# A change to a kernel

A Trainium2 kernel in Tile. Each change is traced through the code before it is run; then its result is given, and at the end why.

## The inputs

From the reference program:

~~~python
D_MODEL = 1024
BATCH = 1
SEQ = 256
DEPTH = 2
GRID_W = 64
CTX_LEN = 256
D_FF = 2816
N_MOD = 9
N_BRANCH = 3
FOURIER_GROUPS = 4
FOURIER_CH = 64
RET_HEADS = 6
RET_QK = 32
RET_V = 64
RET_CHUNK = 128
DIFF_HEADS = 6
DIFF_QK = 32
DIFF_V = 64
Q_BLOCK = 128
ROPE_BASE = 10000.0
EPS = 1e-6
F_W = FOURIER_GROUPS * FOURIER_CH
RET_QW = RET_HEADS * RET_QK
RET_VW = RET_HEADS * RET_V
DIFF_QW = DIFF_HEADS * 2 * DIFF_QK
DIFF_VW = DIFF_HEADS * DIFF_V
D_IN = F_W + 2 * RET_QW + 2 * RET_VW + 2 * DIFF_QW + DIFF_VW + N_BRANCH * D_MODEL
kernel_name = "hybrid_fourier_retention_diffattn_dit"
_drawn_inputs = setup_inputs
def setup_inputs(seed: int = 0) -> dict:
    key = jax.random.key(seed)
    ks = jax.random.split(key, 20)
    f32 = jnp.float32
    def nrm(k, shape, scale):
        return jax.random.normal(k, shape, f32) * scale
    base_logit = jnp.log(2.0 ** (5.0 + jnp.arange(RET_HEADS, dtype=f32)) - 1.0)
    return {
        "x": nrm(ks[0], (BATCH, SEQ, D_MODEL), 1.0),
        "c": nrm(ks[1], (BATCH, D_MODEL), 1.0),
        "ctx": nrm(ks[2], (BATCH, CTX_LEN, D_MODEL), 1.0),
        "c_ctx": nrm(ks[3], (D_MODEL,), 1.0),
        "w_ada": nrm(ks[4], (DEPTH, D_MODEL, N_MOD * D_MODEL), 0.5 * D_MODEL ** -0.5),
        "b_ada": nrm(ks[5], (DEPTH, N_MOD * D_MODEL), 0.02),
        "norm_g": 1.0 + nrm(ks[6], (DEPTH, 3, D_MODEL), 0.02),
        "ffn_w1": nrm(ks[7], (DEPTH, 2, D_MODEL, D_FF), D_MODEL ** -0.5),
        "ffn_w3": nrm(ks[8], (DEPTH, 2, D_MODEL, D_FF), D_MODEL ** -0.5),
        "ffn_w2": nrm(ks[9], (DEPTH, 2, D_FF, D_MODEL), D_FF ** -0.5),
        "w_in": nrm(ks[10], (DEPTH, D_MODEL, D_IN), D_MODEL ** -0.5),
        "ret_decay_logit": base_logit + nrm(ks[11], (DEPTH, 2, RET_HEADS), 0.01),
        "diff_lambda": nrm(ks[12], (DEPTH, 4, DIFF_QK), 0.1),
        "diff_subln": 1.0 + nrm(ks[13], (DEPTH, DIFF_V), 0.02),
        "w_branch_f": nrm(ks[14], (DEPTH, F_W, D_MODEL), F_W ** -0.5),
        "w_branch_r": nrm(ks[15], (DEPTH, RET_VW, D_MODEL), RET_VW ** -0.5),
        "w_branch_d": nrm(ks[16], (DEPTH, DIFF_VW, D_MODEL), DIFF_VW ** -0.5),
        "w_out": nrm(ks[17], (DEPTH, D_MODEL, D_MODEL), D_MODEL ** -0.5),
        "final_g": 1.0 + nrm(ks[18], (D_MODEL,), 0.02),
    }
def setup_inputs(seed=0):
    import zlib
    import numpy as np
    out = dict(_drawn_inputs(seed))
    spreads = {}
    factors = {'norm_g': 5.538, 'diff_subln': 26.972, 'final_g': 8.547}
    for name, (base, spread) in spreads.items():
        noise = np.random.default_rng([zlib.crc32(name.encode()), seed]).standard_normal(out[name].shape)
        drawn = base * np.exp(spread * noise) if base else spread * noise
        out[name] = jnp.asarray(drawn.astype(out[name].dtype))
    for name, factor in factors.items():
        out[name] = (out[name] * factor).astype(out[name].dtype)
    return out
~~~

## The kernel

This version passes the check below. Parts that the changes do not touch are left out, as marked.

~~~python
import math
from contextlib import ExitStack, contextmanager
from itertools import zip_longest
import numpy as np
import concourse.bass as bass
import concourse.tile as tile
from concourse import mybir
from concourse._compat import with_exitstack
F32 = mybir.dt.float32
F32R = mybir.dt.float32r
AF = mybir.ActivationFunctionType
ALU = mybir.AluOpType
AX = mybir.AxisListType
P = 128
D = 1024
KD = D // P
L = 256
NTOK = 2 * L
DEPTH = 2
DFF = 2816
KF = DFF // P
# ... lines 22 to 28 left out
O_F, O_RQ, O_RK, O_RV, O_RG, O_DQ, O_DK, O_DV, O_GT = 0, 256, 448, 640, 1024, 1408, 1792, 2176, 2560
def _constants():
# ... lines 31 to 33 left out
    def swap(half):
        m = np.zeros((P, P), f32)
        for p in range(P):
            m[p ^ half, p] = 1.0
# ... lines 38 to 61 left out
    th = 2 * np.pi * ((t[:, None] * t[None, :]) % L) / L
    nrm = 1.0 / math.sqrt(L * 64)
    cl = np.stack([np.cos(th) * nrm, -np.sin(th) * nrm], 1)
    out["k_dftl"] = np.ascontiguousarray(cl.reshape(2, P, 2, L).transpose(1, 0, 2, 3)).astype(f32)
    return out
@with_exitstack
def dit_kernel(ctx: ExitStack, tc: tile.TileContext, I: dict, out: bass.AP):
    nc = tc.nc
    v, s, te, gp, sy = nc.vector, nc.scalar, nc.tensor, nc.gpsimd, nc.sync
    const = ctx.enter_context(tc.tile_pool(name="const", bufs=1))
    sm = ctx.enter_context(tc.tile_pool(name="sm", bufs=2))
    wr = ctx.enter_context(tc.tile_pool(name="wr", bufs=5))
    wh = ctx.enter_context(tc.tile_pool(name="wh", bufs=4))
    ctx.enter_context(tc.tile_pool(name="pad", bufs=1)).tile([P, 8], F32, name="pad")
    xp = ctx.enter_context(tc.tile_pool(name="xp", bufs=1, side="right"))
    hp = ctx.enter_context(tc.tile_pool(name="hp", bufs=1, side="right"))
    tz = ctx.enter_context(tc.tile_pool(name="tz", bufs=1, side="right"))
    sp = ctx.enter_context(tc.tile_pool(name="sp", bufs=1, side="right"))
    hp.tile([P, 16], F32, name="pad")
    ps = ctx.enter_context(tc.tile_pool(name="ps", bufs=2, space=bass.MemoryType.PSUM))
    def zone(i, dt=F32):
        return tz.tile([P, 3 * D], dt, tag=f"t{i}", name=f"zone{i}")
    def half_zone(i, dt=F32):
        return sp.tile([P, 3 * NTOK], dt, tag=f"v{i}", name=f"half{i}")
    def weight_places(n):
        z = [zone(i, F32R).rearrange("p (a k n) -> p a k n", a=3, k=4) for i in range(2)]
        if n == 2:
            return [(z[0][:, 0], z[0][:, 1]), (z[1][:, 0], z[1][:, 1])]
        return [(z[0][:, i], z[1][:, i]) for i in range(n)]
    def psum(name):
# ... lines 92 to 94 left out
    def cload(name, shape):
        t = const.tile(shape, F32, name=name)
        sy.dma_start(t, I[name])
        return t
    xin = ExitStack()
    xi = xin.enter_context(tc.tile_pool(name="xin", bufs=1))
# ... lines 101 to 106 left out
    def load_tokens(t):
        sy.dma_start(xr[t], I["x" if t < 2 else "ctx"][0, (t % 2) * P:(t % 2 + 1) * P, :])
# ... lines 109 to 111 left out
    sy.dma_start(rows[0:8], I["c"].rearrange("b (k p) -> (b k) p", p=P))
    sy.dma_start(rows[8:16], I["c_ctx"].rearrange("(k p) -> k p", p=P))
    load_tokens(1)
    sy.dma_start(rows[16:64], I["norm_g"].rearrange("l n (k p) -> (l n k) p", p=P))
    sy.dma_start(rows[64:72], I["final_g"].rearrange("(k p) -> k p", p=P))
# ... lines 117 to 127 left out
    X = [xp.tile([P, KD, NTOK], F32, tag="x", name="xT")]
    dram = ctx.enter_context(tc.tile_pool(name="dram", bufs=1, space=bass.MemoryType.DRAM))
# ... lines 130 to 138 left out
    gmod = [const.tile([P, 3, KD, 2], F32, name=f"gmod{l}") for l in range(DEPTH)]
    def load_bias(l):
        br = sm.tile([P, L], F32, tag="sq", name=f"brow{l}")[0:72, 0:P]
        sy.dma_start(br, I["b_ada"][l].rearrange("(k p) -> k p", p=P))
# ... lines 143 to 147 left out
    def modulated(l, m):
        if m % 3 == 1:
            n = m // 3
            v.scalar_tensor_tensor(amod[l][:, n], modT[l][:, m], 1.0, ng[:, l, n].unsqueeze(2).to_broadcast([P, KD, 2]),
                                   op0=ALU.add, op1=ALU.mult)
        if m in (2, 5, 8):
            v.tensor_scalar_mul(gmod[l][:, (2, 8, 5).index(m)], modT[l][:, m], 0.5)
    def ada_first(q, c32):
        ws = []
        for k in range(0, KD, 2):
            ws.append(last_wada if q == 3 and k == KD - 2 else
                      xi.tile([P, 2, 2, L], F32, tag="wada", name="wada", bufs=15))
            for m in range(2):
                sy.dma_start(ws[-1][:, :, m], rowsof(I["w_ada"][0], k, 2, m * D + q * L, L))
# ... lines 162 to 175 left out
        v.tensor_tensor(modT[0][:, 0:2, k2], pa[:, 1, 0:P].rearrange("p (m b r) -> p m b r", m=2, b=2)[:, :, :, 0:2],
                        biasT[0][:, 0:16].rearrange("p (m k) -> p m k", m=2)[:, :, k2].unsqueeze(3)
                        .to_broadcast([P, 2, 2, 2]), ALU.add)
# ... lines 179 to 181 left out
    def ada(l, m, pool):
        acc = pool.tile([P, 2, D], F32, tag="aacc", name="aacc")
        for k in range(KD):
            w = wr.tile([P, D], F32, tag="wr", name="wada")
            sy.dma_start(w, I["w_ada"][l, k * P:(k + 1) * P, m * D:(m + 1) * D])
            for t in range(2):
                if k == 0:
                    v.tensor_scalar_mul(acc[:, t], w, cs[:, k, t:t + 1])
                else:
                    v.scalar_tensor_tensor(acc[:, t], w, cs[:, k, t:t + 1], acc[:, t], op0=ALU.mult, op1=ALU.add)
            yield
        pa = psum_bg(f"pa{l}_{m}")
# ... lines 194 to 200 left out
        v.tensor_tensor(modT[l][:, m].rearrange("p (h b) t -> p h b t", h=2),
                        pa[:, 1, :].rearrange("p (b h t r) -> p h b t r", b=4, h=2, t=2)[:, :, :, :, 0],
                        biasT[l][:, 8 * m:8 * m + 8].rearrange("p (h b) -> p h b", h=2).unsqueeze(3)
                        .to_broadcast([P, 2, 4, 2]), ALU.add)
# ... lines 205 to 214 left out
    def weave(main, fill, share):
        due = 0.0
        live = True
        for _ in main:
# ... lines 219 to 222 left out
        for _ in fill:
            pass
    def load_raw(srcs, nk, n):
        raw = wr.tile([P, nk, n], F32, tag="wr", name="wraw")
        o = 0
        for src in srcs:
            wd = src.shape[-1]
            sy.dma_start(raw[:, :, o:o + wd], src)
            o += wd
        return raw
    def split(srcs, nk, n, own=None, eng=v):
        raw = load_raw(srcs, nk, n) if isinstance(srcs, list) else srcs
        if own:
            hi, lo = own[0][:, 0:nk], own[1][:, 0:nk]
        else:
            hi = wh.tile([P, nk, n], F32R, tag="whi", name="whi")
            lo = wh.tile([P, nk, n], F32R, tag="wlo", name="wlo")
        split_act(hi, lo, raw, eng)
        return hi, lo
    def rowsof(w, k0, nk, c0, n):
        return w[k0 * P:(k0 + nk) * P, c0:c0 + n].rearrange("(k p) n -> p k n", p=P)
    def mm3(o, wt, k, c0, x, start, stop):
        hi, lo = wt
        xh, xl = x
        a, b = hi[:, k, c0:c0 + P], lo[:, k, c0:c0 + P]
# ... lines 248 to 250 left out
    def split_act(hi, lo, src, eng=v):
        s.copy(hi, src)
        eng.tensor_tensor(lo, src, hi.bitcast(F32), ALU.subtract)
    def rsqrt(y, t, ms):
        s.activation(y, ms, AF.Abs_reciprocal_sqrt, bias=eps)
        v.scalar_tensor_tensor(t, ms, EPS, y, op0=ALU.add, op1=ALU.mult)
        v.scalar_tensor_tensor(t, t, -0.5, y, op0=ALU.mult, op1=ALU.mult)
        v.scalar_tensor_tensor(y, t, 1.5, y, op0=ALU.add, op1=ALU.mult)
    class Stats:
        def __init__(self, name):
            self.name, self.n, self.more = name, [0, 0], []
            self.acc = sm.tile([P, NTOK], F32, tag="acc", name=f"acc_{name}", bufs=1)
        def add(self, k, t, apart=False):
# ... lines 264 to 266 left out
            else:
                sq = sm.tile([P, L], F32, tag="sq", name="sq")
                s.activation(sq, X[0][:, k, c], AF.Square)
                if apart:
                    self.more.append(sq)
                else:
                    v.tensor_tensor(self.acc[:, c], self.acc[:, c], sq, ALU.add)
            self.n[t] += 1
        def close(self, t):
            c = slice(t * L, (t + 1) * L)
            assert self.n[t] == KD
            ms = psum_bg(f"ms_{self.name}{t}")[:, 0, 0:L]
            te.matmul(ms, ones, self.acc[:, c], start=True, stop=not self.more)
            for sq in self.more:
                te.matmul(ms, ones, sq, start=False, stop=True)
            tmp = sm.tile([P, L], F32, tag="sq", name="rtmp")
            rsqrt(self.acc[:, c], tmp, ms)
# ... lines 284 to 293 stand in the diff
            v.tensor_tensor(h, X[0][:, k, c], st.acc[:, c], ALU.mult)
        def parts(self, tks, quick=False):
            l, n = self.l, self.n
            for t, k in tks:
                h, a, b = self.raw[t, k], amod[l][:, n, k, t:t + 1], modT[l][:, 3 * n, k, t:t + 1]
                if quick:
                    v.tensor_scalar(h, h, a, b, op0=ALU.mult, op1=ALU.add)
                else:
                    s.activation(h, h, AF.Identity, scale=a, bias=b)
            for t, k in tks:
                hi = self.hi[:, k, t * L:(t + 1) * L]
                if quick:
                    v.tensor_copy(hi, self.raw[t, k])
                else:
                    self.last_act = s.copy(hi, self.raw[t, k])
            for t, k in tks:
                c = slice(t * L, (t + 1) * L)
                self.last_dve = v.tensor_tensor(self.lo[:, k, c], self.raw.pop((t, k)), self.hi[:, k, c].bitcast(F32),
                                                ALU.subtract)
        @contextmanager
        def done(self):
            with tc.issue_after(self.last_act.ins), tc.issue_after(self.last_dve.ins):
                yield
    class Entry(Norm):
        def __init__(self, name, l, n, nt, weights, accs, early=False):
            super().__init__(name, l, n, nt)
            self.weights, self.gets, self.accs, self.early = weights, accs, [], early
        def prepare(self, pool):
            self.places()
            self.chunks = self.weights()
# ... lines 324 to 328 left out
        def unscaled(self, k):
            h = sm.tile([P, L], F32, tag="h", name="h", bufs=4)
            v.tensor_scalar_mul(h, X[0][:, k, 0:L], amod[self.l][:, self.n, k, 0:1])
            split_act(self.xh[:, k, 0:L], self.xl[:, k, 0:L], h)
        def finish(self, st):
            self.cols = sm.tile([P, 2, 2], F32, tag="cols", name="cols", bufs=1)
            for i, acc in enumerate(self.accs):
                v.tensor_copy(self.cols[:, i], acc[:, :, L])
                v.tensor_tensor(X[0][:, 2 * i:2 * i + 2, L:], acc[:, :, 0:L],
                                st.acc[:, 0:L].unsqueeze(1).to_broadcast([P, 2, L]), ALU.mult)
        def gated(self, gt):
            for m in range(2):
                s.activation(gt[:, m], X[0][:, m, L:], AF.Silu, bias=self.cols[:, 0, m:m + 1])
            for m in range(2):
                v.scalar_tensor_tensor(gt[:, m], X[0][:, 2 + m, L:], self.cols[:, 1, m:m + 1], gt[:, m],
                                       op0=ALU.add, op1=ALU.mult)
        def product(self, t, k):
            c = slice(t * L, (t + 1) * L)
            hi, lo = self.hi, self.lo
            if self.early:
                c, hi, lo = slice(0, L + 2), self.xh, self.xl
            if not self.accs:
                self.accs = [get(name) for get, name, _ in self.gets]
            for acc, chunks, (_, _, tiles) in zip(self.accs, self.chunks, self.gets):
                wt, k0, _ = chunks[k // 4]
                for m in range(tiles):
                    mm3(acc[:, m, c], wt, k - k0, m * P, (hi[:, k, c], lo[:, k, c]), k == 0, k == KD - 1)
    class Output:
        def prepare(self, pool):
            self.xg = hp.tile([P, KD, L], F32, tag="hhi", name="xg")
            self.out = hp.tile([P, 2, D], F32, tag="hlo", name="ot")
            for k in range(KD - 2):
                self.scale(k)
        def scale(self, k):
            v.tensor_scalar_mul(self.xg[:, k], X[0][:, k, 0:L], fg[:, k:k + 1])
        def finish(self, st):
            pts = psum("pout"), psum_bg("pout")
            def turn(ks):
                for k in ks:
                    for t in range(2):
                        te.transpose(pts[t][:, k // 4, (k % 4) * P:(k % 4 + 1) * P], self.xg[:, k, t * P:(t + 1) * P], ident)
            turn(range(KD - 2))
            for k in range(KD - 2, KD):
                self.scale(k)
            ms = psum("ms_out")[:, :, 0:1]
            for t in range(2):
                te.matmul(ms[:, t], st.acc[:, t * P:(t + 1) * P], ones[:, 0:1], start=True, stop=False)
            sq, = st.more
            for t in range(2):
                te.matmul(ms[:, t], sq[:, t * P:(t + 1) * P], ones[:, 0:1], start=False, stop=True)
            turn((KD - 2, KD - 1))
            r = sm.tile([P, 2, 2], F32, tag="r", name="r", bufs=1)
            rsqrt(r[:, :, 0:1], r[:, :, 1:2], ms)
            for b in range(2):
                for t in range(2):
                    o = self.out[:, t, b * 512:(b + 1) * 512]
                    if t == 0:
                        s.activation(o, pts[t][:, b], AF.Copy, scale=r[:, t, 0:1])
                    else:
                        v.tensor_scalar_mul(o, pts[t][:, b], r[:, t, 0:1])
                    sy.dma_start(out[0, t * P:(t + 1) * P, b * 512:(b + 1) * 512], o)
    def handover(product, residual, streams, st, entry):
# ... lines 391 to 415 left out
        with tc.manual_schedule(engines={eng.PE, eng.DVE, eng.Activation}):
# ... lines 417 to 420 left out
            for i, g in enumerate(groups):
# ... lines 422 to 431 left out
                if i == 2:
                    st.close(1)
            for tk in groups[-1]:
                entry.product(*tk)
    def residual(gate, d, t, acc):
        c = slice(t * L, (t + 1) * L)
        v.scalar_tensor_tensor(X[0][:, d, c], acc, gate[:, d, t:t + 1], X[0][:, d, c],
                               op0=ALU.mult, op1=ALU.add)
    def product(acc, chunks, x, nt):
        last = chunks[-1][1] + chunks[-1][2] - 1
        for wt, k0, n in chunks:
            for k in range(n):
                for m in range(2):
                    mm3(acc[:, m, 0:nt], wt, k, m * P, (x[0][:, k0 + k, 0:nt], x[1][:, k0 + k, 0:nt]),
                        k0 + k == 0, k0 + k == last)
    def run(gen):
        for _ in gen:
            pass
    def load(w, kt, c0, r0=0, places=None):
        return [(split([rowsof(w, r0 + k, min(4, kt - k), c0, 2 * P)], min(4, kt - k), 2 * P,
                       places and places[k // 4]), k, min(4, kt - k))
                for k in range(0, kt, 4)]
    def to_residual(w, kt, x, nt, gate, st, pool, places, r0=0, entry=None):
        for cg in range(4):
            if st is not None and cg == 3:
                chunks = load(w, kt, cg * 2 * P, r0, places(-(-kt // 4)))
                entry.prepare(pool)
                accs = {}
                def prod(t, d, a=0, b=KF):
                    c = slice(t * L, (t + 1) * L)
                    if a == 0:
                        accs[t, d] = (psum, psum_bg)[d]("py")[:, 0, 0:L]
                    for wt, k0, n in chunks:
                        for k in range(max(a - k0, 0), min(b - k0, n)):
                            mm3(accs[t, d], wt, k, d * P, (x[0][:, k0 + k, c], x[1][:, k0 + k, c]),
                                k0 + k == 0, k0 + k == kt - 1)
                def res(t, d):
                    residual(gate, 2 * cg + d, t, accs[t, d])
                    st.add(2 * cg + d, t, apart=(nt == L and d == 1))
                handover(prod, res, nt // L, st, entry)
            else:
                acc = psum("py")
                for k in range(0, kt, 4):
                    n = min(4, kt - k)
                    wt = split([rowsof(w, r0 + k, n, cg * 2 * P, 2 * P)], n, 2 * P)
                    for i in range(n):
                        for m in range(2):
                            mm3(acc[:, m, 0:nt], wt, i, m * P, (x[0][:, k + i, 0:nt], x[1][:, k + i, 0:nt]),
                                k + i == 0, k + i == kt - 1)
                    yield
                for t in range(nt // L):
                    for d in range(2):
                        residual(gate, 2 * cg + d, t, acc[:, d, t * L:(t + 1) * L])
                        if st is not None:
                            st.add(2 * cg + d, t)
    def ffn_entry(l, f, nt):
        return Entry(f"f{l}{f}", l, 2 * f, nt, lambda: [load(w[l, f], KD, 0) for w in (I["ffn_w1"], I["ffn_w3"])],
                     [(psum, "p1", 2), (psum_bg, "p3", 2)], early=(nt == L))
    class Forms:
        def __init__(self, norm, fp):
            hi, lo = norm.hi, norm.lo
            q = [[(x[:, 4 * c:4 * c + 4, 0:L], x[:, 4 * c:4 * c + 4, L:]) for x in (hi, lo)] for c in range(2)]
# ... lines 494 to 497 left out
            t.append(fp.tile([P, 2, D], F32, tag="aacc", name="ft")[:, 0].rearrange("p (k n) -> p k n", k=4))
            def whole(o, a, b):
                v.tensor_tensor(o, a.bitcast(F32), b.bitcast(F32), ALU.add)
# ... lines 501 to 511 left out
            self.fourth = lambda: split_act(h12, l12, t[0])
            self.b11, self.b21, self.b22, self.t4 = (h11, l11), (h21, l21), (h22, l22), (h12, l12)
            self.t1, self.t2, self.t3 = ((z[0][:, i], z[1][:, i]) for i in range(3))
            self.n = 0
        def places(self):
            if self.n == 0:
                self.half = [half_zone(i) for i in range(2)]
                self.w1 = sp.tile([P, NTOK], F32, tag="w1", name="w1")
            return [x[:, 2 * NTOK:] for x in self.half] + [self.w1]
# ... lines 521 to 534 stand in the diff
            for k in range(4):
                for m in range(2):
                    om, cm = o[:, m * L:(m + 1) * L], slice(m * P, (m + 1) * P)
                    for n, (wt, xt) in enumerate(((whi, x[0]), (whi, x[1]), (wlo, x[0]))):
                        te.matmul(om, wt[:, k, cm], xt[:, k], start=(first and k == m == n == 0),
                                  stop=(k == 3 and m == 1 and n == 2), skip_group_check=True)
# ... lines 541 to 547 stand in the diff
        v.tensor_tensor(s2, s1, a11, ALU.add)
        part(b, s2, fm.t2)
        s.copy(w1, b)
# ... lines 551 to 557 stand in the diff
        part(c, s4, fm.b22)
        v.tensor_tensor(w1, c, w1, ALU.add)
        g1, g2 = gt[:, :, 0:L], gt[:, :, L:]
        q1, p5, w1, b3 = (x.rearrange("p (m n) -> p m n", m=2) for x in (q1, p5, w1, b))
        s.activation(g1, q1, AF.Silu)
        s.activation(g2, w1, AF.Silu)
        v.scalar_tensor_tensor(g2, p5, -1.0, g2, op0=ALU.mult, op1=ALU.mult)
        part(b, raw(wb, 1), fm.t4)
        v.scalar_tensor_tensor(g1, b3, -1.0, g1, op0=ALU.mult, op1=ALU.mult)
    def ffn(l, f, nt, norm, mods, then):
        hhi, hlo = norm.hi, norm.lo
        w1, w3, w2 = I["ffn_w1"][l, f], I["ffn_w3"][l, f], I["ffn_w2"][l, f]
        st = Stats(f"f{l}{f}")
        both = nt == NTOK
# ... lines 572 to 578 stand in the diff
                due[0] -= n
                with norm.done():
                    background(n)
            def weights(n):
# ... lines 583 to 607 stand in the diff
                        norm.gated(gt)
                    else:
                        s.activation(gt, p1[:, :, 0:nt], AF.Silu)
                        v.tensor_tensor(gt, gt, p3[:, :, 0:nt], ALU.mult)
                    split_act(ghi[:, j, 0:nt], glo[:, j, 0:nt], gt)
                    if both and g == 1:
                        with norm.done():
# ... lines 615 to 623 stand in the diff
    def load_mixer_consts():
        mixer_consts.update(perm=cload("k_perm", [P, 2, P]), rope=cload("k_rope", [P, 4, L]),
                            dist=cload("k_dist", [P, 384]))
    lgs, lams, slns = [], [], []
    def mixer_scalars(l):
        z = sm.tile([P, 12], F32, tag="z", name="z", bufs=1)
        sy.dma_start(z, I["ret_decay_logit"][l].rearrange("a h -> (a h)").unsqueeze(0).to_broadcast([P, 12]))
        e = sm.tile([P, 12], F32, tag="z1", name="z1", bufs=1)
        v.tensor_scalar_mul(e, z, -1.0)
        v.tensor_tensor(e, e, z, ALU.min)
        s.activation(e, e, AF.Exp)
        r = sm.tile([P, 12], F32, tag="z2", name="z2", bufs=1)
# ... lines 636 to 638 left out
        r2 = sm.tile([P, 12], F32, tag="z3", name="z3", bufs=1)
        v.tensor_tensor(r2, r, r, ALU.mult)
        q = sm.tile([P, 12], F32, tag="z4", name="z4", bufs=1)
# ... lines 642 to 648 left out
        v.scalar_tensor_tensor(lg[:, 0], q, -2.0, z, op0=ALU.mult, op1=ALU.add)
# ... lines 650 to 652 left out
        lv = sm.tile([P, 4, QK], F32, tag="lv", name="lv", bufs=1)
        sy.dma_start(lv, I["diff_lambda"][l].rearrange("a d -> (a d)").unsqueeze(0).to_broadcast([P, 4 * QK]))
        pr = sm.tile([P, 2, QK], F32, tag="lvp", name="lvp", bufs=1)
        v.tensor_tensor(pr, lv[:, 0:4:2], lv[:, 1:4:2], ALU.mult)
        ls = sm.tile([P, 2], F32, tag="lvs", name="lvs", bufs=1)
# ... lines 658 to 665 left out
        for i in range(2):
            sy.dma_start(sl[64 * i:64 * i + 64], I["diff_subln"][l].unsqueeze(1))
        v.tensor_scalar_mul(sl, sl, 1.0 - lam_init)
        slns.append(sl)
    def in_weights(l, segs, c):
        runs = []
        for sg in segs:
            for c0, wd in sg:
                if runs and runs[-1][0] + runs[-1][1] == c0:
                    runs[-1][1] += wd
                else:
                    runs.append([c0, wd])
        return split([rowsof(I["w_in"][l], 4 * c, 4, c0, wd) for c0, wd in runs], 4, sum(wd for _, wd in runs))
    def mixer_entry(l):
        first = [[(O_RQ, P)], [(O_RK, P)]], [[(O_RQ + P, 64), (O_RK + P, 64)], [(O_DK, P)]]
        return Entry(f"m{l}", l, 1, NTOK, lambda: [[(in_weights(l, sg, c), 4 * c, 4) for c in range(2)] for sg in first],
                     [(psum, "pj", 2), (psum, "pj", 2)])
    def mixer(l, nq, entry, mods, then):
        nt = NTOK
# ... lines 685 to 687 left out
        hhi, hlo = entry.hi, entry.lo
        win = I["w_in"][l]
        st = Stats(f"m{l}")
        shared = nq > L
        def hx(k, n):
            return hhi[:, k, 0:n], hlo[:, k, 0:n]
# ... lines 694 to 711 left out
        with tc.tile_pool(name=f"mx{l}", bufs=1) as mp:
# ... lines 713 to 717 left out
            pending[:] = [ada(*m, mp) for m in mods]
            def tick(n=1):
                with entry.done():
                    background(n)
            mixed = [None, mp.tile([P, 4, nq], F32, name=f"mixB{l}") if shared else X[0][:, 0:4, L:NTOK]]
            ml = ExitStack()
            mq = ml.enter_context(tc.tile_pool(name=f"mq{l}", bufs=1))
            mt = ml.enter_context(tc.tile_pool(name=f"mt{l}", bufs=2))
            def roped(dst, a, n, which, parts):
                rt = mt.tile([P, 2, L], F32, tag="rt", name="rt")
                raw, t1 = rt[:, 0], rt[:, 1]
                s.copy(raw, a[:, 0:L])
# ... lines 730 to 732 left out
                def rotate():
                    pp = psum_bg("pp")
                    te.matmul(pp[:, 0, 0:L], perm[:, which], raw, start=True, stop=True)
                    v.tensor_tensor(t1, raw, rope[:, 2 * which], ALU.mult)
                    v.tensor_tensor(raw, pp[:, 0, 0:L], rope[:, 2 * which + 1], ALU.mult)
                    for t, (p0, p1) in zip(dst, parts):
                        v.tensor_tensor(t[0:p1 - p0, 0:L], t1[p0:p1], raw[p0:p1], ALU.add)
                later.append(rotate)
            rqt = mq.tile([P, 2, NTOK], F32, tag="aT0", name="rq")
            rkt = mq.tile([P, 2, NTOK], F32, tag="aT1", name="rk")
            rq, rk = [rqt[:, 0], rqt[:, 1]], [rkt[:, 0], rkt[:, 1]]
            def rev(j, a):
                if j == 0:
                    roped([rq[0]], a[:, 0:nq], nq, 0, [(0, P)])
                else:
                    roped([rk[0]], a, nt, 0, [(0, P)])
            for j in range(2):
                rev(j, entry.accs[0][:, j])
            roped([rq[1], rk[1]], entry.accs[1][:, 0], nt, 0, [(0, 64), (64, P)])
            if shared:
                dk = [mq.tile([P, NTOK], F32, name=f"dk{j}") for j in range(3)]
                dq = [mq.tile([P, nq], F32, name=f"dq{j}") for j in range(3)]
            else:
                dk = [z0[:, 5 * nq + j * NTOK:5 * nq + (j + 1) * NTOK] for j in range(3)]
                o = 3 * nq + 4 * HEADS * DV
                dq = [z1[:, o + j * nq:o + (j + 1) * nq] for j in range(3)]
            roped([dk[0]], entry.accs[1][:, 1], nt, 1, [(0, P)])
            if shared:
                kept = dram.tile([P, KD, NTOK], F32, name="kept")
                sy.dma_start(kept, X[0])
            stacks = {}
            def stack_places():
                if shared:
                    both = xp.tile([P, KD, NTOK], F32R, tag="x", name="qk")
                    return both[:, 0:4], both[:, 4:8]
                return (mq.tile([P, 4, nq], F32R, tag="qs", name="qs", bufs=2),
                        mq.tile([P, 4, NTOK], F32R, tag="ks", name="ks", bufs=2))
            def stack(q, k, qs, ks, heads, tags):
                ENG = (v.tensor_copy, s.copy)
                n = 0
                for src, dst, lows in ((k, ks, (0, 0, 1)), (q, qs, (0, 1, 0))):
                    w, rows = dst.shape[-1], slice(0, 32 * heads)
                    part = [(mt if tags[i] == "rt" else mq).tile([P, NTOK], F32R, tag=tags[i], name=f"part{i}")[rows, 0:w]
                            for i in range(2)]
                    split_act(part[0], part[1], src[rows, 0:w])
                    for hm in range(heads):
                        for a in range(3):
                            o, i = dst[32 * a:32 * a + 32, hm], part[lows[a]][32 * hm:32 * hm + 32].bitcast(F32)
# ... lines 781 to 787 left out
            def proj_tok(c0, dst):
                accs = [psum("pv"), psum_bg("pv")]
                for c in range(KD // 2):
                    hi, lo = split([rowsof(win, c * 2, 2, c0, 384)], 2, 384)
                    for j in range(4):
                        o = accs[j // 2][:, j % 2, 0:384]
                        ts = slice(j * P, (j + 1) * P)
                        for k in range(2):
                            kk = 2 * c + k
                            te.matmul(o, hhi[:, kk, ts], hi[:, k], start=(kk == 0), stop=False)
                            te.matmul(o, hhi[:, kk, ts], lo[:, k], start=False, stop=False)
# ... lines 799 to 805 stand in the diff
            proj_tok(O_RV, rv)
            rstacks = [stack_places()]
            if shared:
                both = mp.tile([P, 4, nq], F32R, tag="mixA", name="qk2")
                rstacks.append((both[:, 0:2], both[:, 2:4]))
            else:
                rstacks.append(stack_places())
            for i in range(2):
                run(stack(rq[i], rk[i], *rstacks[i], (4, 2)[i], ("g0", "g1")))
            proj_tok(O_DV, dv)
            uT, rg = br[2][:, 0:2], mixed[1][:, 0:3]
            def silu2(j, a):
                s.activation(rg[:, j], a, AF.Tanh, scale=0.5)
                v.scalar_tensor_tensor(rg[:, j], rg[:, j], 1.0, a, op0=ALU.add, op1=ALU.mult)
            def projections():
                yield from proj([[(O_DK + P, P)], [(O_DK + 2 * P, P)]], nt,
                                lambda j, a: roped([dk[1 + j]], a, nt, 1, [(0, P)]))
# ... lines 823 to 829 left out
                yield from stacked(0, ("g0", "g1"))
# ... lines 831 to 835 left out
            def fourier():
                dftc = wr.tile([P, 2, P], F32, tag="wr", name="dftc")
                sy.dma_start(dftc, I["k_dftc"])
                dftl = wr.tile([P, 2, 2, L], F32, tag="wr", name="dftl")
                sy.dma_start(dftl, I["k_dftl"])
# ... lines 841 to 855 left out
            def readout(n, finish):
                for j in range(3):
                    o = br[n][:, j, 0:nq]
                    tmp = mt.tile([P, 2, NTOK], F32, tag="big", bufs=2 if shared else 3, name="osq")
# ... lines 860 to 865 left out
            def retention():
                for j in range(HEADS // 2):
                    masks = []
                    mask = half_zone(1).rearrange("p (a b) -> p a b", a=4)
                    with entry.done():
                        for h in (2 * j, 2 * j + 1):
                            lf, lb = slice(h, h + 1), slice(6 + h, 7 + h)
                            m1, m2 = mask[:, 2 * (h % 2)], mask[:, 2 * (h % 2) + 1]
                            m3 = mt.tile([P, NTOK], F32, tag="rt", name="m3")[:, 0:384]
                            v.tensor_scalar(m1, dist, 0.0, lg[:, 0, lf], op0=ALU.max, op1=ALU.mult)
                            v.tensor_scalar(m2, dist, 0.0, lg[:, 1, lb], op0=ALU.min, op1=ALU.mult)
                            v.tensor_tensor(m1, m1, m2, ALU.add)
                            s.activation(m1, m1, AF.Exp)
                            v.tensor_tensor(m1[:, P:2 * P], m1[:, P:2 * P], ident, ALU.add)
                            s.activation(m2, dist, AF.Exp, scale=lg[:, 0, lf], bias=lg[:, 2, lf])
                            s.activation(m3, dist, AF.Exp, scale=lg[:, 1, lb], bias=lg[:, 2, lb])
                            v.tensor_tensor(m2, m2, m3, ALU.add)
                            masks.append((m1, m2))
                    for t in range(nq // L):
                        keys = (0, 1, 2, 3) if t == 0 else (2, 3)
                        sds = []
                        for i in range(2):
# ... lines 888 to 890 left out
                            sd = mt.tile([P, 4, L], F32, tag="big", bufs=2 if shared else 3, name="sd")
                            for n, jt in enumerate(keys):
                                te.matmul(pS[:, n // 2, (n % 2) * L:(n % 2 + 1) * L], hk[0:96, h % 4, jt * P:(jt + 1) * P],
                                          hq[0:96, h % 4, t * L:(t + 1) * L], start=True, stop=True)
                            for n, jt in enumerate(keys):
# ... lines 896 to 916 left out
            def attention():
                depth = 1 if shared else 2
                late = []
                for j in range(HEADS // 2):
# ... lines 921 to 925 left out
                    for t in range(nq // L):
                        k0, nk = (0, 4) if t == 0 else (2, 2)
                        aT = []
                        for it in range(2):
                            for i in range(2):
# ... lines 931 to 934 left out
                                ex = mt.tile([P, 2, 512], F32, tag="big", bufs=2 if shared else 3, name="ex")
                                for m in range(2):
                                    te.matmul(pS[:, m, 0:nk * P], qs[0:96, 2 * i + m, ts],
                                              ks[0:96, 2 * i + m, k0 * P:(k0 + nk) * P], start=True, stop=True)
                                v.reduce_max(nm, pS[:, :, 0:nk * P], axis=AX.X)
                                v.tensor_scalar_mul(nm, nm, -SCALE)
                                for m in range(2):
                                    s.activation(ex[:, m, 0:nk * P], pS[:, m, 0:nk * P], AF.Exp, scale=SCALE,
# ... lines 943 to 945 left out
                                v.tensor_scalar_mul(ex[:, 0, 0:nk * P], ex[:, 0, 0:nk * P], sums[:, 0:1])
                                v.scalar_tensor_tensor(ex[:, 1, 0:nk * P], ex[:, 1, 0:nk * P], sums[:, 1:2],
                                                       ex[:, 0, 0:nk * P], op0=ALU.mult, op1=ALU.add)
                                def values(j=j, t=t, it=it, i=i, k0=k0, nk=nk, ex=ex, aT=aT):
# ... lines 950 to 952 left out
                                    for kt in range(nk):
                                        te.transpose(pT[:, 0, kt * P:(kt + 1) * P], ex[:, 1, kt * P:(kt + 1) * P], ident)
                                    s.copy(aT[i][:, 0:nk, it * P:(it + 1) * P],
                                           pT[:, 0, 0:nk * P].rearrange("p (k t) -> p k t", k=nk))
                                    if it == 0 or i == 0:
                                        return None
                                    def pv():
                                        for kt in range(nk):
                                            for i in range(2):
                                                h = 2 * j + i
                                                te.matmul(pT[DV * i:DV * (i + 1), 1, 0:L],
                                                          dv[:, k0 + kt, h * DV:(h + 1) * DV], aT[i][:, kt],
                                                          start=(kt == 0), stop=(kt == nk - 1),
# ... lines 966 to 983 left out
            wb = [(I["w_branch_f"][l], 2), (I["w_branch_r"][l], 3), (I["w_branch_d"][l], 3)]
            def merged(n, get, pool):
                w, nk = wb[n]
                bh, bl = (half_zone(i, F32R).rearrange("p (a b) -> p a b", a=3)[:, 0:nk, 0:nq] for i in range(2))
                split_act(bh, bl, br[n][:, :, 0:nq])
                late = None
                for d in range(0, KD, 2):
                    acc = get("pg")
                    for c in range(2):
                        wt = split([rowsof(win, 4 * c, 4, O_GT + n * D + d * P, 256)], 4, 256)
# ... lines 994 to 1002 left out
                    gts = [pool.tile([P, NTOK], F32, tag=f"g{m}", name="gt")[:, 0:nq] for m in range(2)]
                    for m in range(2):
                        s.activation(gts[m], acc[:, m, 0:nq], AF.Tanh, scale=0.5)
                    wt = split([rowsof(w, 0, nk, d * P, 256)], nk, 256, eng=gp)
                    def branch(d=d, gts=gts, wt=wt):
                        acc = get("pb")
                        for m in range(2):
                            for k in range(nk):
                                mm3(acc[:, m, 0:nq], wt, k, m * P, (bh[:, k], bl[:, k]), k == 0, k == nk - 1)
                        for m in range(2):
                            o, gt = mixed[d // 4][:, d % 4 + m], gts[m]
                            to = o if n == 0 else gt
                            v.scalar_tensor_tensor(to, gt, 1.0, acc[:, m, 0:nq], op0=ALU.add, op1=ALU.mult)
                            if n > 0:
                                v.tensor_tensor(o, o, gt, ALU.add)
                    late = branch
                late()
                yield
            def fills():
                yield from merged(0, psum_bg, mq)
                yield from merged(1, psum_bg, mq)
            weave(attention(), fills(), 0.6 if nq > L else 1.1)
            readout(2, attention_out)
            ml.close()
            if shared:
# ... lines 1028 to 1033 stand in the diff
                mlo = mm.tile([P, KD, nq], F32R, name="mlo")
                for d in range(0, KD, 2):
                    split_act(mhi[:, d:d + 2, 0:nq], mlo[:, d:d + 2, 0:nq], mixed[d // 4][:, d % 4:d % 4 + 2])
                for n, _ in enumerate(to_residual(I["w_out"][l], KD, (mhi, mlo), nq, gmod[l][:, 2], st, mm, weight_places,
                                                  entry=then)):
                    tick(2)
        return st
    def start():
        entry = ffn_entry(0, 0, NTOK)
        entry.places()
        v.memset(c32, 0.0)
        st = Stats("x")
        w13 = I["ffn_w1"][0, 0], I["ffn_w3"][0, 0]
        eng = mybir.EngineType
        with tc.manual_schedule(engines={eng.PE, eng.DVE, eng.Activation}):
            s.activation(warm, eps, AF.Silu)
            ms = ms4
            raw = [load_raw([rowsof(w, 0, 4, 0, 2 * P)], 4, 2 * P) for w in w13]
            steps = [ada_first(q, c32) for q in range(4)]
            for q in range(4):
                if q == 3:
                    raw += [load_raw([rowsof(w, 4, 4, 0, 2 * P)], 4, 2 * P) for w in w13]
# ... lines 1056 to 1079 left out
            v.tensor_copy(st.acc, pr)
            entry.accs = [psum("p1"), psum_bg("p3")]
            tks = [[(t, k) for k in (2 * q, 2 * q + 1) for t in range(2)] for q in range(4)]
            for tk in tks[0]:
                entry.scale(st, *tk)
            chunks = [split(raw[i], 4, 2 * P, eng=gp) for i in range(2)]
            run(steps[0])
            for q in range(4):
                more = steps[q + 1] if q < 3 else iter(())
                for _ in zip(range(2 if q == 0 else 4), more):
# ... lines 1090 to 1092 left out
                if q == 2:
                    chunks = [split(raw[i], 4, 2 * P, eng=gp) for i in (2, 3)]
                if q < 3:
                    for tk in tks[q + 1]:
                        entry.scale(st, *tk)
                for i, k in enumerate((2 * q, 2 * q + 1)):
                    for acc, wt in zip(entry.accs, chunks):
                        for m in range(2):
                            mm3(acc[:, m, :], wt, k % 4, m * P, (entry.hi[:, k], entry.lo[:, k]), k == 0, k == KD - 1)
                        next(more, None)
        xin.close()
        return entry
    load_tokens(2)
    load_tokens(3)
    bias = load_bias(0)
    after = start()
    entry = mixer_entry(0)
    ffn(0, 0, NTOK, after, [(0, m) for m in range(2, 6)], entry)
    load_mixer_consts()
    with after.done():
# ... lines 1113 to 1127 stand in the diff
    import concourse.bacc as _bacc
    from concourse.bass_utils import run_bass_kernel_spmd as _run
    nc = _bacc.Bacc("TRN2", target_bir_lowering=False, num_devices=1, dynamic_dma_scratch_size=2048)
    arrays, args = {}, {}
    for name in _INS:
        arrays[name] = np.ascontiguousarray(inputs[name])
    arrays.update(_constants())
    for name, a in arrays.items():
        args[name] = nc.dram_tensor(name, a.shape, mybir.dt.from_np(a.dtype), kind="ExternalInput").ap()
# ... lines 1137 to 1141 left out
~~~

## The check

Each version is built for the chip and then run in the instruction-level simulator with its race detector on. The run must end, and the outputs must be finite and agree with the reference within bounds. A version can fail by a data race, a semaphore race, a deadlock, NaN or inf, wrong values, a read of memory that it has not written, or a refusal by the build. The simulator fills memory that was never written with NaN and refuses most reads of bytes that still belong to an earlier tile. Tile gives a tile its slot at its first write; tiles of one tag take their slots in the order in which the code first writes them, while other ready work may be reordered; a deadlock over slots is found when the kernel is built.

## Change 1, to the kernel above

~~~diff
--- before.py
+++ after.py
@@ -284,10 +284,11 @@
     class Norm:
         def __init__(self, name, l, n, nt):
             self.name, self.l, self.n, self.nt = name, l, n, nt
-            self.raw = {}
+            self.raw, self.shift = {}, 16 if name == "m0" else 0
         def places(self):
-            self.hi = hp.tile([P, KD, NTOK], F32R, tag="hhi", name=f"hhi_{self.name}")
-            self.lo = hp.tile([P, KD, NTOK], F32R, tag="hlo", name=f"hlo_{self.name}")
+            self.hi, self.lo = (hp.tile([P, KD * NTOK + 32], F32R, tag=x, name=f"{x}_{self.name}")
+                                [:, self.shift:self.shift + KD * NTOK].rearrange("p (k n) -> p k n", k=KD)
+                                for x in ("hhi", "hlo"))
         def scale(self, st, t, k):
             c = slice(t * L, (t + 1) * L)
             h = self.raw[t, k] = sm.tile([P, L], F32, tag="h", name="h", bufs=4)
@@ -521,14 +522,16 @@
         def sum_place(self):
             self.n += 1
             return self.half[self.n % 2][:, 0:D].rearrange("p (k n) -> p k n", k=4)
-    def seven(fm, wa, wb, c0, gt):
+    def seven(fm, wa, wb, c0, gt, fp):
         q1, p5, w1 = fm.places()
         pab, pc = psum("p1"), psum_bg("p3")
         b, c, a = pab[:, 0], pab[:, 1], pc[:, 0]
-        def raw(w, i, *more):
-            t = load_raw([rowsof(w, 4 * i, 4, c0, 2 * P)], 4, 2 * P)
-            for w, i in more:
-                gp.dma_start(t, rowsof(w, 4 * i, 4, c0, 2 * P), accum_op=ALU.add)
+        def raw(w, i):
+            return load_raw([rowsof(w, 4 * i, 4, c0, 2 * P)], 4, 2 * P)
+        def both(tag, first, second):
+            t = fp.tile([P, 4, 2 * P], F32, tag=tag, name=tag, bufs=2)
+            sy.dma_start(t, rowsof(first[0], 4 * first[1], 4, c0, 2 * P))
+            gp.dma_start(t, rowsof(second[0], 4 * second[1], 4, c0, 2 * P), accum_op=ALU.add)
             return t
         def part(o, w, x, first=False):
             whi, wlo = split(w, 4, 2 * P)
@@ -541,7 +544,8 @@
         a11 = raw(wa, 0)
         part(b, a11, fm.b11, True)
         s.copy(q1, b)
-        s1 = raw(wb, 0, (wb, 1))
+        s1 = both("s1", (wb, 0), (wb, 1))
+        s3 = both("s3", (wb, 0), (wa, 0))
         part(c, s1, fm.t1, True)
         s.copy(p5, c)
         s2 = fm.sum_place()
@@ -551,7 +555,7 @@
         a12 = raw(wa, 1)
         part(a, a12, fm.b21, True)
         v.tensor_tensor(q1, a, q1, ALU.add)
-        part(b, raw(wa, 0, (wb, 0)), fm.t3)
+        part(b, s3, fm.t3)
         v.tensor_tensor(p5, b, p5, ALU.add)
         s4 = fm.sum_place()
         v.tensor_tensor(s4, s2, a12, ALU.add)
@@ -572,7 +576,7 @@
         with tc.tile_pool(name=f"ffn{l}{f}", bufs=1) as fp:
             pending[:] = [ada(*m, fp) for m in mods]
             due = [0.0]
-            rates = (1.25, (len(mods) * (KD + 1) - 5) / 20) if both else (0.8, 0.0)
+            rates = (1.25, (len(mods) * (KD + 1) - 13) / 20)
             def tick(rate):
                 due[0] += rate
                 n = int(due[0] + 1e-6)
@@ -583,25 +587,26 @@
                 if both:
                     return weight_places(n)
                 return [tuple(fp.tile([P, 4, 2 * P], F32R, name=f"e{i}{x}") for x in ("hi", "lo")) for i in range(n)]
-            for half, (g0, g1) in enumerate(((0, 6), (6, 11))):
+            for g0, g1 in ((0, 4), (4, 8), (8, 11)) if both else ((0, 6), (6, 11)):
                 nk = 2 * (g1 - g0)
                 if both:
-                    ghi = fp.tile([P, 12, NTOK], F32R, tag="ghi", name="ghi")
-                    glo = fp.tile([P, 12, NTOK], F32R, tag="glo", name="glo")
+                    ghi = fp.tile([P, 8, NTOK], F32R, tag="ghi", name="ghi")
+                    glo = fp.tile([P, 8, NTOK], F32R, tag="glo", name="glo")
                 else:
                     ghi, glo = (zone(i, F32R).rearrange("p (k n) -> p k n", k=12) for i in range(2))
                 for g in range(g0, g1):
                     j = slice(2 * (g - g0), 2 * (g - g0) + 2)
                     gt = fp.tile([P, 2, NTOK], F32, tag="gt", name="gt")[:, :, 0:nt]
                     if both and g > 2:
-                        seven(fm, w1, w3, g * 2 * P, gt)
+                        seven(fm, w1, w3, g * 2 * P, gt, fp)
                         split_act(ghi[:, j, 0:nt], glo[:, j, 0:nt], gt)
+                        tick(1)
                         continue
                     p1, p3 = norm.accs if g == 0 else (psum("p1"), psum_bg("p3"))
                     if g > 0:
                         for acc, w in ((p1, w1), (p3, w3)):
                             product(acc, load(w, KD, g * 2 * P), (hhi, hlo), nt)
-                            if g == 2 or not both:
+                            if g == 2:
                                 tick(rates[0])
                                 tick(rates[0])
                     if g == 0 and norm.early:
@@ -615,9 +620,10 @@
                             fm = Forms(norm, fp)
                     if both and g == 2:
                         fm.fourth()
-                for _ in to_residual(w2, nk, (ghi, glo), nt, gmod[l][:, f], st if half else None, fp, weights, 2 * g0,
-                                     then):
-                    tick(rates[1])
+                for _ in to_residual(w2, nk, (ghi, glo), nt, gmod[l][:, f], st if g1 == KF // 2 else None, fp, weights,
+                                     2 * g0, then):
+                    if both:
+                        tick(rates[1])
         assert not pending or next(pending[0], None) is None
         return st
     mixer_consts = {}
@@ -799,7 +805,6 @@
                             te.matmul(o, hlo[:, kk, ts], hi[:, k], start=False, stop=(kk == KD - 1))
                     if c == 1:
                         drain()
-                    tick()
                 for j in range(4):
                     s.copy(dst[:, j], accs[j // 2][:, j % 2, 0:384])
             rv = half_zone(0).rearrange("p (a b) -> p a b", a=4)
@@ -1028,6 +1033,8 @@
                 X[0] = xp.tile([P, KD, NTOK], F32, tag="x", name="xT")
                 sy.dma_start(X[0], kept)
             with tc.tile_pool(name=f"mm{l}", bufs=1) as mm:
+                if not shared:
+                    mm.tile([P, 16], F32, name="pad")
                 for n, _ in enumerate(merged(2, psum_bg, mm)):
                     tick(n % 4 > 0)
                 mhi = mm.tile([P, KD, nq], F32R, name="mhi")
@@ -1113,15 +1120,15 @@
         for l in range(DEPTH):
             mixer_scalars(l)
     after = ffn_entry(0, 1, NTOK)
-    mixer(0, NTOK, entry, [(0, m) for m in (6, 7, 8)], after)
+    mixer(0, NTOK, entry, [(0, m) for m in (6, 7)], after)
     load_bias(1)()
     entry = ffn_entry(1, 0, NTOK)
-    ffn(0, 1, NTOK, after, [(1, m) for m in range(4)], entry)
+    ffn(0, 1, NTOK, after, [(0, 8)] + [(1, m) for m in range(4)], entry)
     after = mixer_entry(1)
-    ffn(1, 0, NTOK, entry, [(1, m) for m in range(4, 8)], after)
+    ffn(1, 0, NTOK, entry, [(1, m) for m in range(4, 9)], after)
     entry = ffn_entry(1, 1, L)
     mixer(1, L, after, [], entry)
-    ffn(1, 1, L, entry, [(1, 8)], Output())
+    ffn(1, 1, L, entry, [], Output())
 _INS = ["x", "c", "ctx", "c_ctx", "w_ada", "b_ada", "norm_g", "ffn_w1", "ffn_w3", "ffn_w2", "w_in",
         "ret_decay_logit", "diff_lambda", "diff_subln", "w_branch_f", "w_branch_r", "w_branch_d", "w_out", "final_g"]
 def kernel(**inputs):
~~~

### Trace

1. The diff, hunk by hunk.
   - `Norm`: `hhi`/`hlo` become flat tiles of 4096+32 elements, viewed as [P, 8, 512], offset 16 for "m0".
   - `seven`: new `both` puts two-DMA sums into `fp` tags `s1`, `s3` (4 KiB, bufs=2). `s3` is issued early and used in the `fm.t3` product.
   - `rates`: the second rate becomes `(len(mods) * (KD + 1) - 13) / 20`.
   - `ffn`: three passes (0,4),(4,8),(8,11) when `both`; `ghi`/`glo` go from 12 to 8 rows. There is one `tick(1)` after each `seven`, and `st` goes only to the last pass.
   - Mixer: the `tick()` in `proj_tok` goes, and an `mm` pad appears.
   - Calls: (0,8) moves from mixer 0 to ffn(0,1), and (1,8) to ffn(1,0).

2. `Norm.places`. 16+4096=4112 ≤ 4128, so the view stays inside the tile. The start moves 64 bytes, a multiple of 4. Each partition's row is contiguous, so `[:, k, c]` still steps within a partition. `Output` uses the same tags with smaller tiles. Nothing is lost here.

3. `both` in `seven`. Does the accumulating DMA race the plain one? Both write the same tile `t`, and Tile tracks write-after-write on it and emits the wait. The Trainium skill's DMA page requires the first DMA's full semaphore in this case and puts accumulation on GpSimd; `gp.dma_start(..., accum_op=ALU.add)` is on GpSimd. Source and destination are both F32, so there is no cast.
   Sums: `s1` = w3 block 0 + w3 block 1, and `s3` = w3 block 0 + w1 block 0, the same terms as before. `s3` feeds only the `fm.t3` product, so the value is unchanged.

4. Space. `s1` and `s3` take 2·2·4096 = 16384 bytes. `ghi` and `glo` shrink by 2·4·512·4 = 16384 bytes. The net in `fp` is zero; `hp` grows by 256 bytes. The total cannot be formed from the printed lines.

5. The three passes. For g0=0, 4, 8, nk=8, 8, 6 and r0=0, 8, 16; the last rows are 16..21, and KF=22. `j` reaches 6:8 of 8. `g1 == KF // 2` holds only at 11, for both lists. `places(2)` returns two chunk places. `prod` clamps its range with min/max, so kt=6 is covered; the ranges that `handover` passes are left out.

6. Non-`both` call: `mods` is empty, so the rate is (0-13)/20, negative. Is it used? `if both: tick(rates[1])` guards it. The g==2 ticks run with `pending` empty.

7. Background work in the `both` calls: is it still finished in total? The ticks are 4·1.25 = 5 at g==2, plus 8·1 from `seven` = 13. The yields of `to_residual` are 8+8+6 = 22. For 4 mods: 13+22·1.15 = 38.3 ≥ 36. For 5 mods: 13+22·1.6 = 48.2 ≥ 45. Totals suffice.

8. Totals are not enough, because a gate must be written before the first residual in program order. Who writes the gate of ffn(0,0)? The call passes mods `[(0, m) for m in range(2, 6)]`, and `to_residual` gets `gmod[l][:, f]` = `gmod[0][:, 0]`. That slice is written by `modulated(0, 2)`, index 0 of (2, 8, 5), from `modT[0][:, 2]`. `ada_first` writes only `modT[0][:, 0:2]`. So `ada(0, 2)`, the first pending generator, has to end before the first `residual`.

9. Steps that `ada` needs: `yield` stands inside `for k in range(KD)`, so there are 8 yields before `pa = psum_bg(...)`. The write of `modT` comes after them, so it is reached on the ninth `next` at the earliest. The factor `KD + 1` in the rates is the same nine.

10. Steps given before the first residual, old code: 5 at g==2, none at g=3..5. Pass one had nk=12, so cg 0 yielded at k=0, 4, 8, each with rate (36-5)/20 = 1.55. 5+4.65 = 9.65, so nine whole steps, exactly enough.

11. The same count, new code.
    - g=0 and g=1 give none; the tick in `product`'s loop is under `if g == 2`.
    - g=2: `due` is 1.25, 0.25+1.25, 0.5+1.25, 0.75+1.25, giving n = 1, 1, 1, 2, so 5.
    - g=3: `tick(1)` gives 6.
    - cg 0 now has nk=8, so yields at k=0 and k=4. The rate is (36-13)/20 = 1.15: 7.15, then 8.3. n is 1 and 1, so the total is 8.
    The generator then resumes past the k loop into `residual(gate, 0, 0, ...)`. `ada(0, 2)` is paused on its eighth yield, after k=7, with `modT[0][:, 2]` and `gmod[0][:, 0]` unwritten.

12. Could something else complete it? The body of `background` is left out. `tick` hands it n, and the totals in the rates treat n as a count of generator steps. No printed line between `pending[:] = ...` and this residual advances it otherwise. The read in `v.scalar_tensor_tensor(X[0][:, d, c], acc, gate[:, d, t:t + 1], ...)` therefore precedes, in program order, the only write of that slice. Tile orders a later write after the read, so no wait repairs it.

13. The remaining gates. ffn(0,1): its gate is index 1 from (0,8), now its first mod; 6+2·1.6 = 9.2, nine steps, enough. ffn(1,0) uses (1,2), done in ffn(0,1); ffn(1,1) uses (1,8), done in ffn(1,0). Mixer 0 needs (0,3..5), complete by 38 steps. Mixer 0's own mods fall from 27 to 18 steps with ticks removed; its other ticks are partly left out, so that total stays open.

14. Weighing: sums, shapes, offsets and gate indices close. The certain fault on the printed counts is in the very first `ffn`: eight background steps where nine are needed, so the residual reads `gmod[0][:, 0]` before anything wrote it. NaN fill would follow, but the unwritten read is met first. The doubt left is the unseen `background`. Forecast: a read of memory never written.

Verdict before the run: it reads memory that it has not written, or goes out of bounds (chance of passing: 14 in 100).

### Result

The version read memory that it had not written, or went out of bounds.

~~~text
RuntimeError: Attempt to read data for sbuf tensor gmod0_124 (id: 25) accessed memory that's uninitialized
~~~

## Trying a fix

Steps 8 to 11 found it: the tensor gmod0 in the message is `gmod[0]`, whose slice 0 the first residual reads after eight steps of `ada(0, 2)`, where nine are needed. Raising `rates[0]` to 1.5 supplies the ninth before that read.

~~~diff
--- before.py
+++ after.py
@@ -577,5 +577,5 @@
             pending[:] = [ada(*m, fp) for m in mods]
             due = [0.0]
-            rates = (1.25, (len(mods) * (KD + 1) - 13) / 20)
+            rates = (1.5, (len(mods) * (KD + 1) - 13) / 20)
             def tick(rate):
                 due[0] += rate
~~~

The four ticks at g == 2 now give 1, 2, 1, 2 steps, six in all; g == 3 makes seven, and the two yields at 1.15 make nine, so `gmod[0][:, 0]` is written first. In ffn(0,1) the count is ten. The sixth step adds one weight load at g == 2 and no tile size changes. The main risk is a second fault behind the first, in the mixer's reduced ticks, the new space or the unseen `background`. Chance of passing: 80 in 100.

The patched version passed the check.

The run confirms that a ninth step before the first residual clears the message. It shows the outputs in bounds in the simulator; the patched version was not run on a chip. The patch cures the fault: the gate's write now precedes its read in program order. It gives up nothing of the change, but moves one background step earlier, into g == 2. A second rate of 1.5 or more would give nine steps too.

## Why change 1 failed

For most reads, a tile's bytes must be written by an instruction that the code traces before the one that reads them: Tile orders conflicting accesses to the same bytes as they are traced and moves no later write of them ahead of an earlier read. The rule comes from the trace order and the message. Before the change, the third yield of the first column group, which nk=12 gave, supplied the ninth step. On a chip the residual would multiply by whatever bytes SBUF held, so values would be wrong; not run.

The trace in hindsight. Step 11 decided it, with the nine of step 9; both hold, and so does step 10's 9.65. Step 12 rested on the left-out body of `background`, taken as one step per unit of n; the message and the passing run support that reading. Step 9 also left room for unprinted lines after `psum_bg`, with "at the earliest"; the run shows that the ninth step suffices here. Three points were left open: step 4's space total, the ranges that `handover` passes in step 5, and step 13's mixer 0 total. The failing version was built and reached a read in simulation, so space did not stop the build. The patched version passed with the same tiles, the same three passes and the same mixer calls, which answers the ranges and the mixer total for the simulator.

To carry over. When a change splits a loop or alters the rates that drive a background generator, count the whole steps given before each first consumer of its result, not only the total over the block.
